# A change to a kernel

A Trainium2 kernel in raw Bass. Each change is traced through the code before it is run; then its result is given, and at the end why.

## The inputs

From the reference program:

~~~python
D_MODEL = 1024
BATCH = 1
SEQ = 256
DEPTH = 2
CHUNK = 64
N_MEM = 256
N_BRANCH = 5
BRANCH_WIDTH = D_MODEL // 2
N_HEADS = 4
HEAD_DIM = BRANCH_WIDTH // N_HEADS
SB_BLOCK = 128
GMLP_BLOCK = 128
GM_GROUPS = 4
CONV_WIDTH = 4
ROPE_BASE = 10000.0
EPS = 1e-6
_first_inputs = first_inputs
_narrow_inputs = first_inputs
XA_HEADS = 4
XA_HD = D_MODEL // XA_HEADS
W_A = D_MODEL
H_A = 8
HD_A = W_A // H_A
CONV_A = 4
C_RG = 8.0
W_B = D_MODEL // 2
POOL_WINDOWS = (2, 4, 8, 16)
G_B = len(POOL_WINDOWS)
HD_B = W_B // G_B
IN_AB = 2 * W_A + W_B
OUT_AB = W_A + W_B
CONV_C = 31
D_FF = 3 * D_MODEL
CONV_F = 3
N_EVEN = (DEPTH + 1) // 2
N_ODD = DEPTH // 2
_drawn_inputs = setup_inputs
def setup_inputs(seed=0):
    out = dict(first_inputs(seed))
    for name, value in second_inputs(seed + 1).items():
        if name != "x":
            out[name + "_2"] = value
    return out
def setup_inputs(seed=0):
    import zlib
    import numpy as np
    out = dict(_drawn_inputs(seed))
    spreads = {}
    factors = {'ab_norm_2': 6.898,
     'a_conv_b_2': 4.79,
     'a_gate_x_b_2': 8.0,
     'a_gate_a_b_2': 8.0,
     'b_group_b_2': 8.0,
     'c_norm_2': 25.709,
     'c_b_pw1_2': 47.451,
     'c_dw_b_2': 36.162,
     'c_ln_g_2': 33.012,
     'c_ln_b_2': 64.0,
     'c_b_pw2_2': 52.904,
     'xa_norm_2': 8.0,
     'xa_mem_norm_2': 8.0,
     'f_norm_2': 4.029,
     'f_dw_b_2': 8.0,
     'final_norm_2': 7.738}
    for name, (base, spread) in spreads.items():
        noise = np.random.default_rng([zlib.crc32(name.encode()), seed]).standard_normal(out[name].shape)
        drawn = base * np.exp(spread * noise) if base else spread * noise
        out[name] = jnp.asarray(drawn.astype(out[name].dtype))
    for name, factor in factors.items():
        out[name] = (out[name] * factor).astype(out[name].dtype)
    return out
~~~

## The kernel

This version passes the check below. Parts that the changes do not touch are left out, as marked.

~~~python
import concourse.bass as bass
import numpy as np
from concourse import mybir
from contextlib import ExitStack
F32 = mybir.dt.float32
F32R = mybir.dt.float32r
I32 = mybir.dt.int32
ACT = mybir.ActivationFunctionType
ALU = mybir.AluOpType
AX = mybir.AxisListType
P = 128
S, D = 256, 1024
# ... lines 13 to 15 left out
H, HD = 4, P
EPS = 1e-6
# ... lines 18 to 23 left out
TRI = 3 * P
# ... lines 25 to 32 left out
C_ID, C_TRI, C_LKM, C_NB, C_MLN, C_GMM = 0, 128, 256, 640, 1024, 1152
C_DEC, C_INV, C_ONE = 1280, 2304, 2368
# ... lines 35 to 40 left out
    for at, inner, valid, other in ((C_LKM, -1.0, 0.0, -1.0), (C_NB, 0.0, -BIG, 0.0)):
# ... lines 42 to 48 left out
        at = C_DEC + 2 * P * h
# ... lines 50 to 75 left out
    def at(self, name, stage=None):
        return self.known[stage or self.stage, name] if self.known else 1
# ... lines 78 to 83 left out
def build(nc, A, out, known):
    kn = known or [None] * 4
    now = [None]
    PC, SC, VC, GC = (Count(kn[i], now) for i in range(4))
    ctx = ExitStack()
    with ctx:
        def sb(name, shape, dt=F32):
            return ctx.enter_context(nc.sbuf_tensor(name, shape, dt))
        def sem(name):
            return ctx.enter_context(nc.semaphore(name))
        xs = sb("x_tokens", [P, NT, D])
        h_hi = sb("h_hi", [P, KD, S], F32R)
        h_lo = sb("h_lo", [P, KD, S], F32R)
        memT = sb("mem_features", [P, KD, S])
        with nc.sbuf_tensor("weights_lo", [P, RAW, 1024], F32R) as low_of_raw:
            w_lo = low_of_raw
        raw = sb("weights_raw", [P, RAW, 1024])
        w_hi = sb("weights_hi", [P, SPLIT, 1024], F32R)
        with nc.sbuf_tensor("arena_parts", [P, 24, 1024], F32R) as parts_of_arena:
            arr = parts_of_arena
        arena = sb("arena", [P, 24, 1024])
        with nc.sbuf_tensor("constants_parts", [P, C_ALL], F32R) as parts_of_constants:
            mask_r = parts_of_constants[:, C_MLN:C_MLN + P]
        cst = sb("constants_sb", [P, C_ALL])
        wsT = sb("spatial_weights", [P, 4, P])
        with nc.sbuf_tensor("ident_parts", [P, P], F32R) as over_rows:
            ident_r = over_rows
        rows = sb("vector_rows", [P, P])
        rows2 = sb("vector_rows_2", [P, 6 * P])
        cols = sb("vector_columns", [P, 104])
        cols2 = sb("vector_columns_2", [P, 616])
        brow = sb("row_vectors", [P, 2048])
        trig = sb("cos_sin", [P, 2, NT, 64])
        pos_i = sb("positions_int", [P, NT], I32)
# ... lines 118 to 128 stand in the diff
        hi_done, lo_done = sem("hi_done"), sem("lo_done")
        ident_in, const_in, x0_in, x1_in, mem_in = (sem(n) for n in ("ident_in", "const_in", "x0_in", "x1_in", "mem_in"))
        gain_in, pos_in, bif_in, rows_in, rows2_in, mem2_in = (sem(n) for n in ("gain_in", "pos_in", "bif_in", "rows_in", "rows2_in", "mem2_in"))
        brow_in, win_in, out_done = (sem(n) for n in ("brow_in", "win_in", "out_done"))
        def sec(i, n=1):
            return arena[:, i:i + n, :].rearrange("p a n -> p (a n)")
        def tok(i):
            return arena[:, i, :].rearrange("p (t n) -> p t n", t=NT)
        def tok4(i):
            return arena[:, i, :].rearrange("p (t h n) -> p t h n", t=NT, h=H)
        def feat(i, n=1):
            return sec(i, n).rearrange("p (j s) -> p j s", s=S)
        def featr(i, n=1):
            return arr[:, i:i + n, :].rearrange("p a (j s) -> p (a j) s", s=S)
        def rows_of(i, n=2):
            return sec(i, n).rearrange("p (t n) -> p t n", t=NT)
        def con(at, n=P):
# ... lines 146 to 150 left out
        ident, ones = con(C_ID), con(C_ONE)
# ... lines 152 to 168 left out
        def diag(ft, d):
            return sec(DIAG[ft][d // 16], 2)[:, d % 16 * P:(d % 16 + 1) * P]
        GATES = lambda b: two(f"yT{b}") + four(f"gate{b}", f"up{b}")
        ORDER = {}
        for l in range(DEPTH):
            ORDER[f"L{l}"] = ((pick("cols", 0) if l == 0 else two("mk")) + four("hT") + (pick("cols", 1) if l == 0 else []) + two("sbq", "sbk") + pick("mlif", 0)
# ... lines 175 to 180 left out
            ORDER[f"X{l}"] = (pick("v", 2, 3) + four("hT", "q") + pick("s", 0, 1) + pick("p", 0, 1) + pick("s", 2, 3) + pick("oT", 0, 1)
                              + pick("p", 2, 3) + pick("o", 0, 1) + pick("oT", 2, 3) + pick("o", 2, 3))
            ORDER[f"F{l}"] = ((pick("k", 0, 1) if l == 0 else []) + four("hT", "o")
                              + [g for j in range(6) for g in two(f"g{j}", f"u{j}")])
        ORDER["AB"] = (pick("k", 0, 1) + four("hT") + two("pu") + four("rec") + pick("k", 2, 3) + two("pl")
                       + four("ga", "gx", "gate") + pick("v", 0, 1) + four("o"))
        ORDER["C"] = (pick("k", 2, 3) + four("hT") + pick("cb", 0) + pick("ca", 0) + pick("y", 0) + pick("cb", 1) + pick("ca", 1)
# ... lines 188 to 192 left out
        for stage in ("L0", "L1", "AB", "X0", "F0", "C", "X1", "F1"):
            for name, i in ORDER[stage]:
# ... lines 195 to 197 left out
                else:
                    own = range(BANKS)
                    if stage[0] == "F":
                        own = [4 + i] if name in ("o", "k") or (stage, name) == ("F1", "hT") else range(4)
                    b = min((b for b in own if b not in held), key=lambda b: touched[b])
                    BEFORE[stage, name, i] = last.get(b)
                    if name in HELD.values() or (stage[0] == "X" and name == "v") or (stage, name) == ("C", "y"):
                        held.add(b)
# ... lines 206 to 315 left out
        def splitter(C, emit):
# ... lines 317 to 320 left out
            def for_tile(name, i, stage=None):
                n, u = PC.split_at((name, i), stage), PC.unit_at((name, i), stage)
# ... lines 323 to 325 left out
            def past(name, i, more, stage=None):
                if known:
                    up_to(PC.split_at((name, i), stage) + more)
# ... lines 329 to 331 left out
        def _(sp):
# ... lines 333 to 335 left out
            for n, (split, src) in enumerate(UNITS):
# ... lines 337 to 339 left out
                if n >= RAW:
                    sp.wait_ge(pe_done, PC.at(n - RAW, "unit"))
# ... lines 342 to 347 left out
                    sp.dma_start(dst, src).then_inc(raw_full[r], 16)
            sp.wait_ge(vec_done, VC.at("final0", "end"))
            sp.dma_start(out[0][0:P, :], rows_of(0)[:, 0, :]).then_inc(out_done, 16)
            sp.wait_ge(act_done, SC.at("half", "end"))
            sp.dma_start(out[0][P:S, 0:W], rows_of(0)[:, 1, 0:W]).then_inc(out_done, 16)
            sp.wait_ge(vec_done, VC.at("final1", "end"))
            sp.dma_start(out[0][P:S, W:D], rows_of(0)[:, 1, W:D]).then_inc(out_done, 16)
            sp.wait_ge(out_done, 48)
# ... lines 356 to 362 stand in the diff
            for l in range(DEPTH):
                for src, r0, n in ((A["norm_pre"][l].rearrange(r128, c=P), 0, 8),
                                   (A["mem_norm"][l].rearrange(r128, c=P), 8, 8),
                                   (A["conv_q"][l].rearrange("k (r c) -> (k r) c", c=P), 16, 16),
                                   (A["conv_k"][l].rearrange("k (r c) -> (k r) c", c=P), 32, 16),
                                   (A["gm_bs"][l], 48, 4)):
                    pool.dma_start(rows[52 * l + r0:52 * l + r0 + n, :], src).then_inc(rows_in, 16)
            for n, name in enumerate(("b_igate", "b_fgate")):
# ... lines 371 to 376 left out
            def layer_rows(l):
                for name, o, n in (("norm_post", 0, D), ("gm_ln_g", D, W), ("gm_ln_b", D + W, W)):
                    pool.dma_start(brow[:, o:o + n], A[name][l].rearrange("(a n) -> a n", a=1).to_broadcast([P, n]))\
# ... lines 380 to 408 left out
                assert at == 120
            pool.wait_ge(pe_done, PC.at(("cols", 0), "L0"))
            for dst, src in todo:
                pool.dma_start(dst, src).then_inc(rows2_in, 16)
            assert len(todo) * 16 == ROWS2
            for l in range(DEPTH):
                GC.enter(f"L{l}")
                if l:
                    pool.wait_ge(pe_done, PC.at(("up4", 3), "L0"))
# ... lines 418 to 423 stand in the diff
            pool.dma_start(sec(17), A["windows"]).then_inc(win_in, 16)
            pool.wait_ge(vec_done, VC.at("res", "L1"))
            pool.dma_start(brow[:, 0:D], A["c_b_pw2_2"].to_broadcast([P, D])).then_inc(brow_in, 16)
            def diagonals(ft, ds):
                for d in ds:
                    c = COL_C + 48 + 8 * (30 - d) + ft
                    ins = nc.gpsimd.tensor_scalar(diag(ft, d), ident, cols2[:, c:c + 1], 1.0, ALU.mult, ALU.mult)
                ins.then_inc(pool_done, GC(f"diag{ft}{ds[0]}"))
            pool.dma_start(brow[:, D:2 * D], A["final_norm_2"].rearrange("(a d) -> a d", a=1).to_broadcast([P, D]))\
                .then_inc(brow_in, 16)
            GC.enter("C")
            pool.wait_ge(pe_done, PC.at(("oT", 3), "X0"))
            diagonals(5, range(31))
            diagonals(7, range(16))
            pool.wait_ge(pe_done, PC.at(("o", 3), "F0"))
            diagonals(6, range(31))
            pool.wait_ge(pe_done, PC.at(("hT", 3)))
# ... lines 441 to 445 left out
            for d in range(1, 31):
                c = COL_C + 48 + 8 * (30 - d) + ft
                nc.gpsimd.tensor_scalar(tap[:, d:S], feat(2, 2)[:, ft, 0:S - d], cols2[:, c:c + 1], 1.0, ALU.mult, ALU.mult)\
                    .then_inc(pool_done, GC())
                pool.wait_ge(pool_done, GC.n)
                nc.gpsimd.tensor_tensor(yp[:, d:S], yp[:, d:S], tap[:, d:S], ALU.add)\
                    .then_inc(pool_done, GC(*([f"dw{ft}"] if d == 30 else [])))
                pool.wait_ge(pool_done, GC.n)
            pool.wait_ge(brow_in, 8 * 16)
            pool.wait_ge(vec_done, VC.at("xn1"))
            for t in range(NT):
                nc.gpsimd.tensor_tensor(xs[:, t, :], xs[:, t, :], brow[:, 0:D], ALU.add).then_inc(pool_done, GC(f"bias{t}"))
        @block.scalar
        def _(act):
            def link(ins, *names):
                ins.then_inc(act_done, SC(*names))
                act.wait_ge(act_done, SC.n)
            def emit(q, n):
                act.wait_ge(raw_full[n % RAW], 16 * (n // RAW + 1))
                if q >= SPLIT:
                    act.wait_ge(pe_done, PC.at(SPLITS[q - SPLIT], "unit"))
# ... lines 467 to 472 left out
            def filled(name, i=0, more=None):
# ... lines 474 to 477 left out
                act.wait_ge(pe_done, PC.at((name, i)))
# ... lines 479 to 518 left out
            def gains(col, c):
                for i in range(4):
                    b = halves(filled("hT", i, 2))
                    for j in range(2):
                        k = 2 * i + j
                        link(nc.scalar.activation(h_hi[:, k, :], b[:, j, :], ACT.Copy, scale=c[:, col + k:col + k + 1]),
                             *(["hT%d" % i] if j else []))
# ... lines 526 to 533 left out
            def layer(l):
                SC.enter(f"L{l}")
                if l == 0:
                    act.wait_ge(pool_done, GC.at("eps"))
# ... lines 538 to 560 left out
                link(nc.scalar.activation(gr[:, 1, :], gr[:, 0, :], ACT.Abs))
                link(nc.scalar.activation(gr[:, 1, :], gr[:, 1, :], ACT.Exp, scale=-1.0))
                link(nc.scalar.activation(gr[:, 1, :], gr[:, 1, :], ACT.Ln, bias=1.0), "mlf.ln")
# ... lines 564 to 590 left out
                sbr = sec(13, 2)
# ... lines 592 to 596 left out
                for h in range(H):
                    e = sbr[:, h * TRI:(h + 1) * TRI]
                    b = filled("sbs", h)
                    link(nc.scalar.activation(e, b[:, 0:TRI], ACT.Abs))
# ... lines 601 to 612 left out
                for h in range(H):
                    e = sbr[:, h * TRI:(h + 1) * TRI]
# ... lines 615 to 625 left out
                mlr = sec(15, 2)
                for h in range(H):
                    b = filled("mld", h)
                    o = h * TRI
                    link(nc.scalar.activation(mlr[:, o:o + S], b[:, 0:S], ACT.Exp, bias=st[:, 3, h:h + 1]))
                    link(nc.scalar.activation(mlr[:, o + S:o + TRI], b[:, S:TRI], ACT.Exp, bias=st[:, 3, H + h:H + h + 1]),
                         ("free", "mld", h), f"mld{h}")
                for name, s in (("mlq", 11), ("mlk", 12)):
                    act.wait_ge(vec_done, after_vec(name + ".conv"))
                    link(nc.scalar.activation(sec(s), sec(s), ACT.Silu), name)
# ... lines 636 to 651 left out
                def head_norm(name):
                    log_exp_table()
                    act.wait_ge(vec_done, after_vec(name + ".cen"))
                    act.wait_ge(pool_done, GC.at("mloz"))
# ... lines 656 to 686 left out
                def gates(b):
# ... lines 688 to 692 left out
                    elif b == 0:
                        act.wait_ge(pool_done, GC.at("mloz"))
# ... lines 695 to 764 left out
            def cross(l):
# ... lines 766 to 771 left out
                pr = sec(2, 2)
# ... lines 773 to 784 left out
                for h in range(2):
                    copy(sec(8, 2)[:, h * 512:(h + 1) * 512], "p", h, ACT.Copy, f"pT{h}")
# ... lines 787 to 792 left out
                for h in range(2, 4):
                    copy(sec(8, 2)[:, h * 512:(h + 1) * 512], "p", h, ACT.Copy, f"pT{h}")
# ... lines 795 to 798 left out
            def ffn(l):
# ... lines 800 to 809 left out
                for j in range(6):
# ... lines 811 to 820 left out
                    link(nc.scalar.activation(sec(j % 2), sec(j % 2), ACT.Gelu_apprx_tanh), f"gelu{j}")
# ... lines 822 to 860 left out
            link(nc.scalar.activation(sec(22)[:, 0:S], sec(22)[:, 0:S], ACT.Ln))
            link(nc.scalar.activation(sec(22)[:, 0:S], sec(22)[:, 0:S], ACT.Exp, scale=-0.5), "rstd")
# ... lines 863 to 878 left out
        def _(dve):
            def link(ins, *names):
                ins.then_inc(vec_done, VC(*names))
                dve.wait_ge(vec_done, VC.n)
            tt, ts, stt = nc.vector.tensor_tensor, nc.vector.tensor_scalar, nc.vector.scalar_tensor_tensor
            def emit(q, n):
                dve.wait_ge(hi_done, q + 1)
                w = width(n)
                if w < W:
                    tt(spread(w_lo[:, n % RAW, W:2 * W]), gate_columns(n), spread(w_hi[:, q % SPLIT, 0:W]).bitcast(F32), ALU.subtract)\
                        .then_inc(lo_done, 1)
                    return
                tt(w_lo[:, n % RAW, 0:w], raw[:, n % RAW, 0:w], w_hi[:, q % SPLIT, 0:w].bitcast(F32), ALU.subtract)\
                    .then_inc(lo_done, 1)
            up_to, for_tile, past = splitter(VC, emit)
            def filled(name, i=0, more=None):
# ... lines 895 to 898 left out
                dve.wait_ge(pe_done, PC.at((name, i)))
# ... lines 900 to 903 left out
            def base(name, t, stage=None):
                dve.wait_ge(act_done, after_act(f"{name}.ss0{t}", stage))
                link(ts(st[:, 9, t:t + 1], st[:, 8, 2 * t:2 * t + 1], 1.0 / D, EPS, ALU.mult, ALU.add), f"{'next' if stage else name}.base{t}")
# ... lines 907 to 915 left out
            def low_part(col, c):
                for i in range(4):
                    b = halves(filled("hT", i, 2))
                    dve.wait_ge(act_done, after_act("hT%d" % i))
                    for j in range(2):
                        k = 2 * i + j
                        link(stt(h_lo[:, k, :], b[:, j, :], c[:, col + k:col + k + 1], h_hi[:, k, :].bitcast(F32),
                                 ALU.mult, ALU.subtract), *([("free", "hT", i), "h_lo%d" % i] if j else []))
            def mem_low(dst, col, c):
                for k in range(KD):
                    dve.wait_ge(act_done, after_act(f"n_hi{k}"))
                    link(stt(dst[1][:, k, :], memT[:, k, :], c[:, col + k:col + k + 1], dst[0][:, k, :].bitcast(F32),
                             ALU.mult, ALU.subtract), *([f"n_lo{k // 2}"] if k % 2 else []))
            def low_of_bank(name, i, hi, lo, waits, *marks):
                b = halves(filled(name, i))
                dve.wait_ge(act_done, after_act(waits))
                link(tt(lo, b, hi.bitcast(F32), ALU.subtract), ("free", name, i), *marks)
            xn = rows_of(22)
            cosv, sinv = (trig[:, a].unsqueeze(2).to_broadcast([P, NT, H, 64]) for a in range(2))
            def angles():
# ... lines 936 to 943 left out
                link(ts(n, ang, float(1 / (2 * np.pi)), MAGIC, ALU.mult, ALU.add))
                link(ts(n, n, MAGIC, None, ALU.subtract))
# ... lines 946 to 949 left out
                link(stt(r, n, -c1_, ang, ALU.mult, ALU.add))
                link(stt(r, n, -c2_, r, ALU.mult, ALU.add))
                link(stt(r, n, -c3_, r, ALU.mult, ALU.add))
# ... lines 953 to 955 left out
                link(ts(r, r, float(np.pi / 2), None, ALU.add))
                link(ts(n, r, float(np.pi), float(-2 * np.pi), ALU.is_gt, ALU.mult))
                link(tt(r, r, n, ALU.add))
                link(ts(cs[:, 0], r, PI, -PI, ALU.min, ALU.max), "trig.in")
            def residual(then):
                for n, t in pieces("X"):
# ... lines 962 to 968 left out
                    link(tt(xv, b[:, :], xv, ALU.add), ("free", "o", 2 * n + t), f"res{n}{t}")
            def layer(l):
# ... lines 971 to 974 left out
                dve.wait_ge(bif_in, 4 * 16)
                link(ts(gr[:, 0, :], b[32:32 + H, 0:S], bif[32:32 + H, l:l + 1], None, ALU.add), "mlf")
                link(ts(gr[:, 2, :], b[0:H, 0:S], bif[0:H, l:l + 1], None, ALU.add), ("free", "mlif", 0))
                dve.wait_ge(act_done, after_act("mlf.ln"))
                link(stt(gr[:, 0, :], gr[:, 0, :], 0.0, gr[:, 1, :], ALU.min, ALU.subtract))
                link(ts(gr[:, 1, :], gr[:, 0, :], 0.0, 1.0, ALU.mult, ALU.add))
                link(nc.vector.tensor_tensor_scan(gr[:, 3, :], gr[:, 1, :], gr[:, 0, :], 0.0, ALU.mult, ALU.add))
                link(tt(gr[:, 2, :], gr[:, 2, :], gr[:, 3, :], ALU.subtract))
# ... lines 983 to 994 stand in the diff
                    angles()
                else:
                    lc = cols2[:, COL_AB + 64:COL_AB + 72]
                    link(ts(lam[:, 1, :], lc, -1.0, 0.0, ALU.mult, ALU.max))
                    dve.wait_ge(act_done, after_act("lam.ln"))
                    link(tt(lam[:, 1, :], lam[:, 1, :], lam[:, 0, :], ALU.add))
                    link(ts(lam[:, 2, :], lam[:, 1, :], -8.0, None, ALU.mult))
                    link(ts(lam[:, 3, :], lam[:, 1, :], 8.0, None, ALU.mult), "lam")
                if l == 0:
                    hi, lo = M_HL["L0"]
                    for i in range(4):
                        b = halves(filled("memT", i))
                        for j in range(2):
                            k = 2 * i + j
                            dve.wait_ge(act_done, after_act(f"m_hi{k | 1}"))
                            link(stt(lo[:, k, :], b[:, j, :], cols[:, 8 + k:9 + k], hi[:, k, :].bitcast(F32),
                                     ALU.mult, ALU.subtract), *([("free", "memT", i), f"m_lo{i}"] if j else []))
                sbr = sec(13, 2)
                for h in range(H):
                    e = sbr[:, h * TRI:(h + 1) * TRI]
                    b = bank(VC, "sbs", h)
                    dve.wait_ge(act_done, after_act(f"sbln{h}"))
                    link(stt(e, b[:, 0:TRI], 0.0, e, ALU.max, ALU.add))
                    link(tt(e, e, con(C_LKM, TRI), ALU.mult), f"sblk{h}")
                def conv(n, name, s):
                    for i in range(2):
                        b = halves(filled(name, i))
                        for j in range(2):
                            ft = 2 * i + j
                            dve.wait_ge(act_done, after_act(f"{name}.tap{ft | 1}"))
                            for d in range(1, 4):
# ... lines 1026 to 1030 left out
                                link(stt(y, b[:, j, 0:S - d], cols[:, c:c + 1], y, ALU.mult, ALU.add), *marks)
                conv(0, "mlq", 11)
                conv(1, "mlk", 12)
                for h in range(H):
                    e = sbr[:, h * TRI:(h + 1) * TRI]
                    b = filled("sbw", h)
                    link(stt(e, b[:, 0:TRI], 0.0, con(C_NB, TRI), ALU.min, ALU.add), f"sblog{h}", ("free", "sbw", h))
# ... lines 1038 to 1041 left out
                mlr = sec(15, 2)
                for h in range(H):
                    e = mlr[:, h * TRI:(h + 1) * TRI]
                    b = filled("mls", h)
                    dve.wait_ge(act_done, after_act(f"mld{h}"))
                    link(stt(e, b[:, 0:TRI], HD ** -0.5, e, ALU.mult, ALU.mult), f"mlsc{h}", ("free", "mls", h))
                def rotary(name, s, d):
# ... lines 1049 to 1052 left out
                    for t in range(NT):
                        link(tt(t1[:, t], x2[:, t], sinv[:, t], ALU.mult))
                        link(tt(y1[:, t], x1[:, t], cosv[:, t], ALU.mult))
                        link(tt(y1[:, t], y1[:, t], t1[:, t], ALU.subtract))
                        link(tt(t2[:, t], x2[:, t], cosv[:, t], ALU.mult))
                        link(tt(y2[:, t], x1[:, t], sinv[:, t], ALU.mult))
                        link(tt(y2[:, t], y2[:, t], t2[:, t], ALU.add), *([name + "r"] if t else []))
# ... lines 1060 to 1065 left out
                def head_norm(name, gate):
                    hb = sec(22).rearrange("p (g n) -> p g n", g=8)
                    link(nc.vector.tensor_reduce(st[:, 6, :], hb, AX.X, ALU.add))
                    link(ts(st[:, 6, :], st[:, 6, :], 1.0 / HD, None, ALU.mult))
                    link(tt(hb, hb, st[:, 6, :].unsqueeze(2).to_broadcast([P, 8, HD]), ALU.subtract), name + ".cen")
                    dve.wait_ge(act_done, after_act(name + ".sq"))
                    link(nc.vector.tensor_reduce(st[:, 6, :], sec(9).rearrange("p (g n) -> p g n", g=8), AX.X, ALU.add))
                    link(ts(st[:, 0, :], st[:, 6, :], 1.0 / HD, EPS, ALU.mult, ALU.add), name + ".ms")
                    dve.wait_ge(act_done, after_act(name + ".rstd"))
                    link(tt(hb, hb, st[:, 1, :].unsqueeze(2).to_broadcast([P, 8, HD]), ALU.mult))
                    link(tt(sec(gate), sec(gate), sec(22), ALU.mult), name + ".y")
                for i in range(4):
                    b = summed(filled("mly", i))[:, :, 0:HD]
                    t, h = i // 2, i % 2 * 2
                    link(tt(tok4(22)[:, t, h:h + 2], b, st[:, 2, 2 * i:2 * i + 2].unsqueeze(2).to_broadcast([P, 2, HD]), ALU.mult),
                         ("free", "mly", i))
                dve.wait_ge(pool_done, GC.at("mloz"))
# ... lines 1083 to 1087 left out
                for t in range(NT):
                    link(ts(st[:, 0, t:t + 1], st[:, 7, 2 * t + 1:2 * t + 2], EPS, None, ALU.add), *(["gm.ms"] if t else []))
                for h in range(H):
                    e = sbr[:, h * TRI:(h + 1) * TRI]
# ... lines 1092 to 1094 left out
                    link(tt(e[:, S:TRI], b[:, S:TRI], dec[:, 0:P], ALU.mult), f"rtsc{h}", ("free", "rts", h))
                dve.wait_ge(act_done, after_act("gm.rstd"))
                for t in range(NT):
                    link(ts(tok(20)[:, t, :], tok(20)[:, t, :], st[:, 7, 2 * t:2 * t + 1], st[:, 1, t:t + 1], ALU.subtract, ALU.mult))
                dve.wait_ge(brow_in, (l + 1) * 48)
                for o, op in ((D, ALU.mult), (D + W, ALU.add)):
                    for t in range(NT):
                        link(tt(tok(20)[:, t, :], tok(20)[:, t, :], brow[:, o:o + W], op), *(["gmln"] if t and op == ALU.add else []))
                b = quarters(filled("wsT"))
                link(tt(wsT[:, :, :], b, con(C_GMM).unsqueeze(1).to_broadcast([P, 4, P]), ALU.mult), "wsT", ("free", "wsT", 0))
# ... lines 1105 to 1109 left out
                for t in range(NT):
                    b = filled("gmy", t)
                    for g in range(4):
                        v = tok4(19)[:, t, g, :]
                        c = 52 * l + 48 + g
                        link(stt(v, b[:, g * P:(g + 1) * P], cols[:, c:c + 1], v, ALU.add, ALU.mult),
# ... lines 1116 to 1121 left out
                link(tt(sec(21), sec(21), sec(19), ALU.mult), "gmy")
# ... lines 1123 to 1132 left out
                def merge(b, tiles=(0, 1, 2, 3)):
                    g = rows_of(8 if b % 2 == 0 else 19)
                    for i in tiles:
# ... lines 1136 to 1142 left out
                        else:
                            link(tt(gv, u[:, :], gv, ALU.mult), ("free", f"up{b}", i))
                            link(tt(mv, mv, gv, ALU.add), *marks)
# ... lines 1146 to 1178 left out
                for t in range(NT):
                    dve.wait_ge(act_done, after_act(f"post.rstd{t}"))
                    for n in range(2):
# ... lines 1182 to 1185 left out
                        link(stt(xs[:, t, at], o[:, t, at], st[:, 1, t:t + 1], xs[:, t, at], ALU.mult, ALU.add), f"res{n}{t}",
# ... lines 1187 to 1195 left out
            for d in range(4):
                w = 2 ** d
                dst = feat(13 + d % 2)
                link(tt(dst[:, d:4, w:S], src[:, d:4, w:S], src[:, d:4, 0:S - w], ALU.add))
                link(nc.vector.tensor_copy(dst[:, d:4, 0:w], src[:, d:4, 0:w]))
                rc = sec(17)[:, d * S:(d + 1) * S]
                link(tt(feat(16)[:, d, :], dst[:, d, :], rc, ALU.mult))
                link(tt(feat(16)[:, d, :], feat(16)[:, d, :], feat(12)[:, d, :], ALU.subtract), *(["pm"] if d == 3 else []))
# ... lines 1204 to 1307 left out
            def taps(i, between):
                acc = halves(bank(VC, "y", i))
                dve.wait_ge(act_done, after_act(f"tap{CONV_DVE[i][1]}"))
                for d in range(1, 31):
                    between(d)
                    for j, ft in enumerate(CONV_DVE[i]):
                        c = w0 + 8 * (30 - d) + ft
                        dst = y[:, ft, d:S] if d == 30 else acc[:, j, d:S]
                        stt(dst, feat(2, 2)[:, ft, 0:S - d], cols2[:, c:c + 1], acc[:, j, d:S], ALU.mult, ALU.add)\
# ... lines 1317 to 1324 left out
            def shared_tap(d):
                if d == KEPT:
                    dve.wait_ge(pe_done, PC.at(("cv", SHARED)))
                c = w0 + 8 * (30 - d) + SHARED
                b = bank(VC, "cv", SHARED)
                stt(b[:, d:S], feat(2, 2)[:, SHARED, 0:S - d], cols2[:, c:c + 1], b[:, d:S], ALU.mult, ALU.add)\
# ... lines 1331 to 1343 left out
            row = sec(22)[:, 0:S]
            link(ts(row, b[:, 0:S], 1.0 / D, None, ALU.mult), ("free", "mu", 0))
            bc = row.unsqueeze(1).to_broadcast([P, 2, S])
            dve.wait_ge(act_done, after_act(f"cv{SHARED}"))
            dve.wait_ge(pool_done, GC.at(f"dw{CONV_POOL}"))
            for u in range(4):
                at = slice(2 * u, 2 * u + 2)
                link(tt(feat(8, 2)[:, at, :], y[:, at, :], bc, ALU.subtract), f"cen{u}")
            b = filled("var", 0)
            link(ts(row, b[:, 0:S], 1.0 / D, EPS, ALU.mult, ALU.add), ("free", "var", 0), "var")
# ... lines 1354 to 1357 left out
            for u in range(4):
# ... lines 1359 to 1361 left out
                link(tt(h_lo[:, at, :], feat(10, 2)[:, at, :], h_hi[:, at, :].bitcast(F32), ALU.subtract), f"c_lo{u}")
            dve.wait_ge(pool_done, GC.at("bias1"))
# ... lines 1364 to 1372 left out
        def _(pe):
            mm = nc.tensor.matmul
            at = [0]
            ALL = (0, 1, 2, 3)
            def begin(name, i=0):
                before = BEFORE[PC.stage, name, i]
# ... lines 1379 to 1387 left out
                return bank(PC, name, i)
            def end(ins, name, i=0):
                ins.then_inc(pe_done, PC((name, i)))
            def unit(k, m):
                n = at[0]
                at[0] += 1
                PC.unit = at[0]
# ... lines 1395 to 1400 left out
                PC.split += 1
# ... lines 1402 to 1407 left out
            def used(ins, *names):
                ins.then_inc(pe_done, PC(*names))
                PC.marks["unit", at[0] - 1] = PC.n
            def passes(w, src):
                return (w[0], src[0]), (w[1], src[0]), (w[0], src[1])
            def proj_T(name, i0=0, src=H_HL, us=ALL, first=True, last=True, ready=None):
                bs = [begin(name, i0 + t) if first else bank(PC, name, i0 + t) for t in range(NT)]
                for u in us:
# ... lines 1416 to 1418 left out
                    for t in range(NT):
                        for kk in range(2):
                            for n, (wp, sp_) in enumerate(passes(w, src)):
                                ins = mm(bs[t][:, :], sp_[:, 2 * u + kk, t * P:(t + 1) * P], wp[:, kk, :],
# ... lines 1423 to 1427 left out
            def proj_F(name, i0=0, src=H_HL, us=ALL, first=True, last=True, ready=None):
                bs = [halves(begin(name, i0 + i) if first else bank(PC, name, i0 + i)) for i in range(2)]
                for u in us:
# ... lines 1431 to 1433 left out
                    for f in range(4):
                        i, j = divmod(f, 2)
                        for kk in range(2):
                            for n, (wp, sp_) in enumerate(passes(w, src)):
                                ins = mm(bs[i][:, j, :], wp[:, kk, f * P:(f + 1) * P], sp_[:, 2 * u + kk, :],
                                         start=first and u == us[0] and kk == 0 and n == 0 and j == 0,
                                         stop=last and u == us[-1] and kk == 1 and n == 2, skip_group_check=True)
# ... lines 1441 to 1443 left out
            def turn(name, i, src):
                b = halves(begin(name, i))
                for j in range(2):
                    for t in range(NT):
                        ins = nc.tensor.transpose(b[:, j, t * P:(t + 1) * P], src[:, t, (2 * i + j) * P:(2 * i + j + 1) * P], ident)
                end(ins, name, i)
            def norm_T():
                bs = [halves(begin("hT", i)) for i in range(4)]
                for t in range(NT):
                    pe.wait_ge(vec_done, VC.at(f"xn{t}"))
                    for i in range(4):
                        for j in range(2):
                            k = 2 * i + j
                            ins = nc.tensor.transpose(bs[i][:, j, t * P:(t + 1) * P], rows_of(22)[:, t, k * P:(k + 1) * P], ident)
                        if t:
                            end(ins, "hT", i)
            def scores(name, h, q, k):
                b = begin(name, h)
                mm(b[:, 0:S], k[:, h, 0:P], q[:, h, :], start=True, stop=True)
                end(mm(b[:, S:TRI], k[:, h, P:S], q[:, h, P:S], start=False, stop=True, skip_group_check=True), name, h)
            def mix(name, t, w, v):
                b = begin(name, t)
                for h in range(H):
                    o = h * TRI
                    y = b[:, h * HD:(h + 1) * HD]
                    if t == 0:
                        ins = mm(y, w[:, o:o + P], v[:, 0, h * HD:(h + 1) * HD], start=True, stop=True)
                    else:
                        mm(y, w[:, o + P:o + S], v[:, 0, h * HD:(h + 1) * HD], start=True, stop=False)
                        ins = mm(y, w[:, o + S:o + TRI], v[:, 1, h * HD:(h + 1) * HD], start=False, stop=True)
                end(ins, name, t)
            def layer(l):
                PC.enter(f"L{l}")
                if l == 0:
# ... lines 1478 to 1480 left out
                    end(nc.tensor.transpose(b[:, 0:8], rows2[0:8, 0:P], ident[0:8, 0:8]), "cols")
# ... lines 1482 to 1485 left out
                if l == 0:
                    pe.wait_ge(rows_in, 10 * 16)
                    b = begin("cols", 1)
                    end(nc.tensor.transpose(b[:, 0:104], rows[0:104, :], ident[0:104, 0:104]), "cols", 1)
# ... lines 1490 to 1495 left out
                for k in range(KD):
                    for n, (wp, sp_) in enumerate(passes(w, H_HL)):
                        ins = mm(b[0:32 + H, 0:S], wp[:, k, 0:32 + H], sp_[:, k, :],
# ... lines 1499 to 1513 left out
                sbr = sec(13, 2)
                for h in range(H):
                    pe.wait_ge(vec_done, VC.at(f"sblk{h}"))
                    b = bank(PC, "sbw", h)
                    e = sbr[:, h * TRI:(h + 1) * TRI]
                    mm(b[:, 0:S], con(C_TRI), e[:, 0:S], start=False, stop=False, skip_group_check=True)
                    mm(b[:, P:S], ones, e[:, S:TRI], start=False, stop=False, skip_group_check=True)
                    end(mm(b[:, S:TRI], con(C_TRI), e[:, S:TRI], start=False, stop=True, skip_group_check=True), "sbw", h)
                proj_T("mlv")
                if l == 0:
                    proj_F("mk", src=M_HL["L0"], ready="m_lo%d")
                pe.wait_ge(vec_done, VC.at("mlrows"))
                b = begin("mle")
                for n, r in enumerate((3, 2)):
                    for t in range(NT):
                        c = 8 * n + 4 * t
                        ins = nc.tensor.transpose(b[:, c:c + H], gr[0:H, r, t * P:(t + 1) * P], ident[0:H, 0:H])
                end(ins, "mle")
# ... lines 1532 to 1541 stand in the diff
                pe.wait_ge(act_done, SC.at("sbw3"))
                for t in range(NT):
                    mix("sby", t, sbr, tok(2))
                proj_T("mlo")
                proj_T("mlz")
                if l == 0:
                    proj_T("mv", src=M_HL["L0"])
                    pe.wait_ge(rows2_in, ROWS2)
                    for i, tiles in enumerate(([(0, 80, 0), (1, 48, COL_C), (2, 124, COL_C + 48), (3, 124, COL_C + 172),
                                                (4, 120, COL_F[0])], [(5, 120, 0)])):
                        b = begin("cols2", i)
                        for t_, n, c in tiles:
                            ins = nc.tensor.transpose(b[:, c:c + n], rows2[0:n, t_ * P:(t_ + 1) * P], ident[0:n, 0:n])
# ... lines 1555 to 1561 left out
                mlr = sec(15, 2)
                for i in range(4):
                    t, b = i // 2, summed(begin("mly", i))
                    for j in range(2):
                        h = i % 2 * 2 + j
                        o = h * TRI
                        if t == 0:
                            ins = mm(b[:, j, :], mlr[:, o:o + P], values_one(0)[:, h, :], start=True, stop=True)
                        else:
                            mm(b[:, j, :], mlr[:, o + P:o + S], values_one(0)[:, h, :], start=True, stop=False)
                            ins = mm(b[:, j, :], mlr[:, o + S:o + TRI], values_one(1)[:, h, :], start=False, stop=True)
# ... lines 1573 to 1587 left out
                for g in range(4):
                    ins = nc.tensor.transpose(b[:, g, :], w[:, g, :], ident)
# ... lines 1590 to 1597 left out
                for t in range(NT):
                    b = quarters(begin("gmy", t))
                    for g in range(4):
                        ins = mm(b[:, g, :], wsT[:, g, :], tok4(20)[:, t, g, :], start=True, stop=True)
                    end(ins, "gmy", t)
                pe.wait_ge(act_done, SC.at("xaq1"))
                for h in range(H):
                    b = halves(begin("xas", h))
                    for t in range(NT):
                        ins = mm(b[:, t, :], feat(2)[:, h, t * P:(t + 1) * P], feat(4)[:, h, :], start=True, stop=True)
# ... lines 1608 to 1623 left out
                for h in range(H):
                    pe.wait_ge(act_done, SC.at(f"xae{h}"))
                    b = halves(begin("xap", h))
                    for m in range(2):
                        for t in range(NT):
                            o = h * 512 + t * S + m * P
                            ins = nc.tensor.transpose(b[:, m, t * P:(t + 1) * P], sec(15, 2)[:, o:o + P], ident)
# ... lines 1631 to 1633 left out
                for t in range(NT):
                    b = begin("xay", t)
                    for h in range(H):
                        for m in range(2):
                            o = h * 512 + m * S + t * P
                            ins = mm(b[:, h * HD:(h + 1) * HD], sec(13, 2)[:, o:o + P], tok(5)[:, m, h * HD:(h + 1) * HD],
# ... lines 1640 to 1658 left out
            PC.enter("AB")
# ... lines 1660 to 1669 left out
            for i in range(2):
                b = halves(begin("pl", i))
                for j in range(2):
                    ins = mm(b[:, j, :], w[:, 2 * i + j, :], feat(16)[:, 2 * i + j, :], start=True, stop=True)
# ... lines 1674 to 1676 left out
            for name in ("ga", "gx"):
                w = unit(8, P)
                for i in range(4):
                    pe.wait_ge(vec_done, VC.at(f"xr{i}"))
                    b = halves(begin(name, i))
                    for j in range(2):
                        ins = mm(b[:, j, :], w[:, 2 * i + j, :], feat(2, 2)[:, 2 * i + j, :], start=True, stop=True)
# ... lines 1684 to 1695 left out
            def cross(l):
                PC.enter(f"X{l}")
# ... lines 1698 to 1702 left out
                def logits(h):
                    b = halves(begin("s", h))
                    for t in range(NT):
                        for d in range(2):
                            ins = mm(b[:, t, :], q[:, 2 * h + d, t * P:(t + 1) * P], k[:, 2 * h + d, :], start=d == 0, stop=d == 1)
                    end(ins, "s", h)
                def p_T(h):
                    pe.wait_ge(vec_done, VC.at(f"pn{h}"))
                    b = halves(begin("p", h))
                    for m in range(2):
                        for t in range(NT):
                            o = h * 512 + t * S + m * P
                            ins = nc.tensor.transpose(b[:, m, t * P:(t + 1) * P], sec(2, 2)[:, o:o + P], ident)
                    end(ins, "p", h)
                def values(h):
                    pe.wait_ge(act_done, SC.at(f"pT{h}"))
                    b = halves(begin("oT", h))
                    for d in range(2):
                        for m in range(2):
                            c = h * 256 + d * P
                            ins = mm(b[:, d, :], v[:, m, c:c + P], sec(8, 2)[:, h * 512 + m * S:h * 512 + (m + 1) * S],
# ... lines 1724 to 1747 left out
            def ffn(l):
                PC.enter(f"F{l}")
# ... lines 1750 to 1770 left out
            def proj_Q(name, q, ready=None):
                b = halves(begin(name, q))
                for u in range(2):
                    w = unit(4, S)
                    for j in range(2):
                        for kk in range(4):
                            if ready and j == 0 and kk % 2 == 0:
                                pe.wait_ge(vec_done, VC.at(ready % (2 * u + kk // 2)))
                            for n, (wp, sp_) in enumerate(passes(w, H_HL)):
                                ins = mm(b[:, j, :], wp[:, kk, j * P:(j + 1) * P], sp_[:, 4 * u + kk, :],
                                         start=u == 0 and kk == 0 and n == 0 and j == 0, stop=u == 1 and kk == 3 and n == 2,
                                         skip_group_check=True)
                    used(ins, *([(name, q)] if u else []))
            mean = []
            def mu(*tiles):
                for k in tiles:
# ... lines 1787 to 1790 left out
                    elif k == CONV_POOL:
                        pe.wait_ge(pool_done, GC.at(f"dw{k}"))
# ... lines 1793 to 1800 left out
            for ft in CONV_PE:
                taps = KEPT if ft == SHARED else 31
                pe.wait_ge(pool_done, GC.at("diag716" if ft == SHARED else f"diag{ft}0"))
                pe.wait_ge(vec_done, VC.at(f"glu{ft}"))
                b = begin("cv", ft)
                for d in range(taps):
                    ins = mm(b[:, d:S], diag(ft, d), feat(2, 2)[:, ft, 0:S - d], start=d == 0, stop=d == taps - 1,
                             skip_group_check=True)
# ... lines 1809 to 1841 left out
    known, before = None, ()
    while known != before:
        before = known
# ... lines 1845 to 1852 left out
~~~

## The check

Each version is built for the chip and then run in the instruction-level simulator with its race detector on. The run must end, and the outputs must be finite and agree with the reference within bounds. A version can fail by a data race, a semaphore race, a deadlock, NaN or inf, wrong values, a read of memory that it has not written, or a refusal by the build. The simulator fills memory that was never written with NaN and refuses most reads of bytes that still belong to an earlier tile.

## Change 1, to the kernel above

~~~diff
--- before.py
+++ after.py
@@ -118,11 +118,12 @@
         pos_f = sb("positions_float", [P, NT])
         bif = sb("gate_biases", [32 + H, DEPTH])
         gr = arena[0:H, 23, :].rearrange("p (r s) -> p r s", s=S)
-        gr_hl = arr[0:H, 22, 0:2 * S].rearrange("p (r s) -> p r s", s=S)
+        stab = arr[:, 22, 0:S]
+        pair_r = sb("pair_parts", [P, 8], F32R)
         st = sb("statistics", [P, 16, 8])
         bst = sb("bn_statistics", [P, 8])
         lam = sb("lambda_columns", [P, 4, 8])
-        epsc = sb("eps_column", [P, 1])
+        epsc = st[:, 10, 0:1]
         ps = [ctx.enter_context(nc.psum_tensor(f"bank{i}", [P, 512], F32)) for i in range(BANKS)]
         pe_done, act_done, vec_done, pool_done = (sem(n) for n in ("pe_done", "act_done", "vec_done", "pool_done"))
         raw_full = [sem(f"raw{i}_full") for i in range(RAW)]
@@ -356,7 +357,7 @@
         @block.gpsimd
         def _(pool):
             GC.enter("L0")
-            nc.gpsimd.memset(epsc[:, :], EPS).then_inc(pool_done, GC("eps"))
+            nc.gpsimd.memset(epsc, EPS).then_inc(pool_done, GC("eps"))
             r128 = "(r c) -> r c"
             gain_rows = A["norm_pre"][0].rearrange(r128, c=P)
             pool.dma_start(rows2[0:8, 0:P], gain_rows).then_inc(gain_in, 16)
@@ -418,6 +419,8 @@
                     pool.dma_start(arena[:, 17:19, :], A["mem_2"][0].rearrange("(t p) d -> p t d", p=P)).then_inc(mem2_in, 16)
                     pool.wait_ge(vec_done, VC.at("res", "L0"))
                     layer_rows(1)
+                pool.wait_ge(pe_done, PC.at(("hT", 3)))
+                nc.gpsimd.memset(stab.bitcast(F32), 0.0).then_inc(pool_done, GC("stab0"))
                 pool.wait_ge(act_done, SC.at("mlz"))
                 nc.gpsimd.tensor_tensor(sec(10), sec(10), sec(9), ALU.mult).then_inc(pool_done, GC("mloz"))
             pool.wait_ge(pe_done, PC.at(("up4", 3), "L1"))
@@ -983,12 +986,14 @@
                 link(nc.vector.tensor_tensor_scan(gr[:, 1, :], gr[:, 2, :], gr[:, 2, :], 0.0, ALU.max, ALU.max))
                 link(ts(gr[:, 0, :], gr[:, 1, :], -1.0, None, ALU.mult))
                 link(tt(gr[:, 3, :], gr[:, 0, :], gr[:, 3, :], ALU.subtract), "mlrows")
-                link(nc.vector.tensor_copy(gr_hl[:, 0, :], gr[:, 0, :]))
+                dve.wait_ge(pool_done, GC.at("stab0"))
+                link(nc.vector.tensor_copy(stab[0:H, :], gr[:, 0, :]))
                 if l == 0:
                     dve.wait_ge(const_in, 16)
                     link(nc.vector.tensor_copy(ident_r[:, :], ident))
                     link(nc.vector.tensor_copy(mask_r, con(C_MLN)))
-                link(tt(gr_hl[:, 1, :], gr[:, 0, :], gr_hl[:, 0, :].bitcast(F32), ALU.subtract), "mlstab")
+                    link(tt(pair_r[:, 0:H], ident[:, 0:H], ident[:, 32:32 + H], ALU.add))
+                link(tt(stab[32:32 + H, :], gr[:, 0, :], stab[0:H, :].bitcast(F32), ALU.subtract), "mlstab")
                 m = rows_of(17 if l else 6)
                 whole_norm(m, m, "mem", "mem.n")
                 if l == 0:
@@ -1532,10 +1537,9 @@
                 pe.wait_ge(vec_done, VC.at("mlstab"))
                 for h in range(H):
                     b = begin("mld", h)
-                    sel = ident_r[0:H, h:h + 1].to_broadcast([H, P])
-                    for n in range(2):
-                        mm(b[:, 0:S], sel, gr_hl[:, n, :], start=n == 0, stop=False, skip_group_check=True)
-                        mm(b[:, S:TRI], sel, gr_hl[:, n, P:S], start=False, stop=False, skip_group_check=True)
+                    sel = pair_r[:, h:h + 1].to_broadcast([P, P])
+                    mm(b[:, 0:S], sel, stab, start=True, stop=False, skip_group_check=True)
+                    mm(b[:, S:TRI], sel, stab[:, P:S], start=False, stop=False, skip_group_check=True)
                     diagonals = b[:, :].rearrange("p (c s) -> p c s", c=2)[:, :, 0:P]
                     end(mm(diagonals, ident_r[:, :], mask_r.unsqueeze(1).to_broadcast([P, 2, P]), start=False, stop=True,
                            skip_group_check=True), "mld", h)
~~~

### Trace

1. The hunks, in order.
- Allocations: `gr_hl` (4 partitions, 512 columns of section 22) is replaced by `stab = arr[:, 22, 0:S]`, an F32R view [128, 256]. `pair_r` is a new F32R tensor [128, 8]. `epsc` becomes `st[:, 10, 0:1]`.
- GpSimd start: the `EPS` memset now writes into `st`, with the same mark "eps".
- GpSimd layer loop: a new wait on `pe_done` at ("hT", 3), then `memset(stab.bitcast(F32), 0.0)` with one more `pool_done` increment, marked "stab0".
- VectorE: a wait on "stab0". The high part goes to `stab[0:4]`, `pair_r[:, 0:4]` is built at l == 0, and the low part goes to `stab[32:36]`.
- TensorE "mld": four K=4 matmuls become two K=128 matmuls with `sel` taken from `pair_r`. The mask matmul is unchanged.

2. Space. `pair_r` adds 32 bytes per partition and the 4-byte `eps_column` is removed. The total cannot be formed because several sizes are left out, and the growth is tiny.

3. `epsc` inside `st`. Does anything overwrite row 10? The printed rows of `st` are 0, 1, 2, 3, 6, 7, 8 and 9. `base` writes `st[:, 9, t:t + 1]` and reads `st[:, 8, 2t]`, both inside their own 8-element rows. ScalarE keeps `act.wait_ge(pool_done, GC.at("eps"))` at l == 0. Other writers of `st` are left out. No printed line touches row 10.

4. Semaphore counts. `pool_done` now runs eps = 1, stab0 (L0) = 2, mloz (L0) = 3, stab0 (L1) = 4, mloz (L1) = 5. Waits use `GC.at(...)`, recomputed by the `while known != before` loop, and `GC.n` is counted in place, so every printed wait moves with the new increments. `at` looks up `stage or self.stage`, so "stab0" resolves per layer. Can value 2 come from the wrong instruction? The mloz multiply stands behind `SC.at("mlz")`. The mlz projection on TensorE follows `pe.wait_ge(vec_done, VC.at("mlstab"))`, and "mlstab" follows the stab0 wait. The increment to 3 therefore cannot precede the one to 2.

5. A cycle of waits? In L0, GpSimd issues the `todo` DMAs after ("cols", 0), then waits for ("hT", 3). `norm_T` needs `xn0` and `xn1` from VectorE, which come before the gate code, and ORDER puts "hT" before "mlif". In L1, GpSimd first passes ("up4", 3) and "res" of L0, issues `layer_rows(1)`, then waits for hT 3 of L1. No printed line that hT 3 of L1 needs is issued later on GpSimd. The chain is hT3, stab0, mlstab, mld, mlz, mloz, and it has no back edge.

6. The memset against section 22. Section 22 holds `xn = rows_of(22)`: sections 22 and 23 viewed as [128, 2, 1024], with token tile 0 in section 22. Its TensorE readers are the transposes in `norm_T`. The t = 0 trips read section 22, and `end(ins, "hT", i)` sits on t = 1. The Trainium skill, "TensorE: Matmul & The Clock Gate", states that matmuls finish in program order, so ("hT", 3) covers all of them. VectorE's writes of `xn` are ordered before them through `pe.wait_ge(vec_done, VC.at(f"xn{t}"))`. For L1, the L0 uses of section 22 (`head_norm`, `tok4(22)`, the mld reads) precede the L1 `xn` writes or the L1 transposes. Between the memset and VectorE's copy, no printed line touches section 22. The write-after-read closes on the ("hT", 3) wait.

7. Are all bytes that the new matmuls read written first? `stab` rows 0..127 and columns 0..255 are zeroed under the same tensor name `arr`. Rows 0..3 and 32..35 are then overwritten after the stab0 wait. TensorE waits on "mlstab". In `pair_r`, only columns 0..3 are read (h = 0..3), and all 128 partitions of them are written before "mlstab" of L0 through `link`. L1 reuses them unchanged. Columns 4..7 are never read. The reads are covered.

8. Values. `pair_r[p, h] = ident[p, h] + ident[p, 32 + h]` is 1 at p = h and p = 32 + h. For h = 0 the output is `stab[0] + stab[32]`, for h = 2 it is `stab[2] + stab[34]`, and for h = 3 it is `stab[3] + stab[35]`. Each is the high part plus the low part, with the other rows contributing 0 × 0. The first matmul has `start=True` on `b[:, 0:256]` with M = 128, which clears the bank's bits on all four quadrants. The second, on columns 256..383, overwrites. The mask matmul addresses columns 0..127 and 256..383, whose bits are set, and it adds. The arithmetic equals the old four-matmul sum.

9. Partition starts of the low-part instruction. The inputs `gr[:, 0, :]` and `stab[0:H, :]` both start at partition 0, and the output starts at 32. The Trainium skill, "VectorE: DVE Perf Modes", says the back end compares the start partitions of the SBUF inputs and refuses a difference. Both are 0 here, so that check is met, and the two-quadrant hang condition does not arise. An output in another quadrant is treated on that page only as a held instruction. In the `pair_r` add, both inputs start at partition 0 and differ only in column. Every neighbouring VectorE instruction is separated by `link`.

10. Producer dtype of the fp32r operand. The matmuls now consume all 128 rows of `stab` as F32R. Rows 0..3 and 32..35 come from VectorE instructions with an F32R output. The other 120 rows come only from `nc.gpsimd.memset(stab.bitcast(F32), 0.0)`, a write into an F32R tensor typed as plain F32. In the printed kernel, every producer of an F32R matmul operand writes through the F32R view: `h_hi`, `h_lo`, `w_lo`, `ident_r`, `mask_r`, and the old `gr_hl`. `.bitcast(F32)` appears only on reads. `ident_r` and `mask_r` are even copied from F32 constants, those of `ident_r` exactly representable, and `arena_parts`, `constants_parts` and `ident_parts` are separate F32R tensors laid over the F32 ones, so F32 writes never carry the F32R tensor's name. This construction points to a build check that an fp32r matmul input be produced as fp32r. The memset is the first F32-typed write under the name `arr`. On this check the Trainium skill does not say anything, so the suspicion rests on the kernel's construction and stays open.

11. Removed lines. The two-trip `for n` loop carried no wait and no increment, and `end(..., "mld", h)` remains in place.

12. Weighing. Ordering, counts, coverage of reads and arithmetic all close on printed lines. The riskiest ordered access, the memset over `xn`, is closed by `pool.wait_ge(pe_done, PC.at(("hT", 3)))`. The open point is step 10. It is static, so it would be met first and on every schedule, before any simulation. Unseen writers of `st` row 10 or section 22 rank below it. The forecast is a refusal by the build over the F32-typed memset that feeds an fp32r matmul, with a pass as the next most likely result.

Verdict before the run: the build refuses it (chance of passing: 40 in 100).

### Result

The version passed the check. It also gave the right result on a Trainium2 chip.

## Why change 1 passed

A near version read memory that it had not written, or went out of bounds:

~~~text
RuntimeError: Attempt to read data for sbuf tensor arena_parts (id: 13) accessed memory that's potentially conflicting with
  - arena (line 91, 
~~~

From that version to this one:

~~~diff
--- before.py
+++ after.py
@@ -421,5 +421,5 @@
                     layer_rows(1)
                 pool.wait_ge(pe_done, PC.at(("hT", 3)))
-                nc.gpsimd.memset(sec(22)[:, 0:S], 0.0).then_inc(pool_done, GC("stab0"))
+                nc.gpsimd.memset(stab.bitcast(F32), 0.0).then_inc(pool_done, GC("stab0"))
                 pool.wait_ge(act_done, SC.at("mlz"))
                 nc.gpsimd.tensor_tensor(sec(10), sec(10), sec(9), ALU.mult).then_inc(pool_done, GC("mloz"))
~~~

The easiest place to break was the zero fill of `stab`. The new K=128 matmuls read all 128 partitions of `stab = arr[:, 22, 0:S]`, while VectorE writes only rows 0..3 and 32..35. Without the fill, the other 120 rows would still hold `xn`, written through `arena`, which is allocated over the bytes that `arena_parts` released when its `with` block ended.

The line `nc.gpsimd.memset(stab.bitcast(F32), 0.0)` keeps this right: it writes those bytes under the name that the matmul reads. The near version zeroed the same bytes as `sec(22)[:, 0:S]`, a view of `arena`, and the message names that pair of tensors: a read of `arena_parts` conflicting with `arena`. It names no instruction; the reader is likely `mm(b[:, 0:S], sel, stab, start=True, ...)`.

The deciding rule comes from the message and the simulator's behaviour: most reads are refused where the bytes belong to another tensor name, and the matmul's read of `stab` is one of them. The passing kernel's `gr_hl` was safe because its 4 rows were fully written through `arr` before use.

The ("hT", 3) and "stab0" waits order the memset on both sides. The near version on a chip: not run; it zeroes the same addresses.

The trace in hindsight. Step 10 went wrong where it counted the memset as a fault under this: "This construction points to a build check that an fp32r matmul input be produced as fp32r." The check was inferred from a coding habit. The step itself admitted that the suspicion "stays open", yet step 12 ranked it first because "It is static". The build accepted the F32-typed memset, so the passing version has no such fault.

The printed code offered another reading: `bitcast(F32)` changes the dtype of the view and keeps the tensor `arena_parts`, which is what the later read needs. Step 7 had already found this ("zeroed under the same tensor name `arr`"), and with steps 4 to 9 closed the forecast should have been a pass.

Step 10's "every producer" also claimed too much: the writers of `w_hi` and of some of the `featr` views are not printed. The counts in step 8 recount correctly, but its "with the other rows contributing 0 × 0" is false for six rows: for h = 0, rows 1..3 and 33..35 of `stab` hold gate values and are multiplied by zero weights, so they still add 0 and the conclusion stands. The values in step 4 count only printed lines, since parts of the GpSimd block before its layer loop are left out.

To carry over. When a change widens a matmul operand inside a tensor laid over another, check that every row read was last written under the reader's tensor name; here a `bitcast` view kept that name and passed the build. A refusal guessed from coding habit alone should not outrank risks that printed lines close.
